# A change to a kernel

A Trainium2 kernel in raw Bass. Each change is traced through the code before it is run; then its result is given, and at the end why.

## The inputs

From the reference program:

~~~python
D_MODEL = 2048
BATCH = 1
SEQ = 256
DEPTH = 1
DEC_BATCH = 8
DEC_SEQ = 4
PAST_LEN = 2048
PAGE_SIZE = 128
A_HEADS = 8
A_DK = 128
A_DV = 128
A_KEY_WIDTH = A_HEADS * A_DK
A_WIDTH = A_HEADS * A_DV
HGRN_CHUNK = 64
B_HEADS = 16
B_KV_HEADS = 4
B_GROUP = B_HEADS // B_KV_HEADS
B_HD = 64
B_WIDTH = B_HEADS * B_HD
B_KV_WIDTH = B_KV_HEADS * B_HD
WINDOW = 128
ATTN_SCALE = 1.0 / math.sqrt(B_HD)
NEG_LOGIT = -1e30
LB_FLOOR = 1e-20
N_BUCKETS = 32
MAX_DISTANCE = 128
MIX_WIDTH = A_WIDTH + B_WIDTH
SPLIT_POINTS = (A_KEY_WIDTH,
                2 * A_KEY_WIDTH,
                2 * A_KEY_WIDTH + A_WIDTH,
                2 * A_KEY_WIDTH + 2 * A_WIDTH,
                2 * A_KEY_WIDTH + 2 * A_WIDTH + B_WIDTH,
                2 * A_KEY_WIDTH + 2 * A_WIDTH + B_WIDTH + B_KV_WIDTH)
IN_WIDTH = 2 * A_KEY_WIDTH + 2 * A_WIDTH + B_WIDTH + 2 * B_KV_WIDTH
D_FF = ((8 * D_MODEL // 3 + 255) // 256) * 256
RMS_EPS = 1e-6
_drawn_inputs = setup_inputs
def setup_inputs(seed: int = 0) -> dict:
    key = jax.random.key(seed)
    ks = jax.random.split(key, 20)
    w = min(WINDOW, PAST_LEN)
    def nrm(k, shape, scale):
        return scale * jax.random.normal(k, shape, jnp.float32)
    return {
        'x_prompt': nrm(ks[0], (BATCH, SEQ, D_MODEL), 1.0),
        'x_sample': nrm(ks[1], (DEC_BATCH, DEC_SEQ, D_MODEL), 1.0),
        'cache_k': nrm(ks[2], (DEPTH, DEC_BATCH, w, B_KV_HEADS, B_HD), 1.0),
        'cache_v': nrm(ks[3], (DEPTH, DEC_BATCH, w, B_KV_HEADS, B_HD), 1.0),
        'state_hgrn': nrm(ks[4], (DEPTH, DEC_BATCH, A_HEADS, A_DK, A_DV), 0.5),
        'norm_mix': 1.0 + nrm(ks[5], (DEPTH, D_MODEL), 0.02),
        'w_in': nrm(ks[6], (DEPTH, D_MODEL, IN_WIDTH), D_MODEL ** -0.5),
        'lower_bounds': 1.0 + nrm(ks[7], (DEPTH, A_KEY_WIDTH), 0.1),
        'hgrn_norm': 1.0 + nrm(ks[8], (DEPTH, A_DV), 0.02),
        'q_norm': 1.0 + nrm(ks[9], (DEPTH, B_HD), 0.02),
        'k_norm': 1.0 + nrm(ks[10], (DEPTH, B_HD), 0.02),
        'attn_sinks': nrm(ks[11], (DEPTH, B_HEADS), 0.5),
        'rel_bias_table': nrm(ks[12], (N_BUCKETS, B_HEADS), 0.5),
        'w_out': nrm(ks[13], (DEPTH, MIX_WIDTH, D_MODEL), MIX_WIDTH ** -0.5),
        'norm_ffn': 1.0 + nrm(ks[14], (DEPTH, D_MODEL), 0.02),
        'w_gate': nrm(ks[15], (DEPTH, D_MODEL, D_FF), D_MODEL ** -0.5),
        'w_up': nrm(ks[16], (DEPTH, D_MODEL, D_FF), D_MODEL ** -0.5),
        'w_down': nrm(ks[17], (DEPTH, D_FF, D_MODEL), D_FF ** -0.5),
    }
def setup_inputs(seed=0):
    import zlib
    import numpy as np
    out = dict(_drawn_inputs(seed))
    spreads = {}
    factors = {'hgrn_norm': 6.212, 'q_norm': 26.227, 'attn_sinks': 82.73, 'norm_ffn': 4.018}
    for name, (base, spread) in spreads.items():
        noise = np.random.default_rng([zlib.crc32(name.encode()), seed]).standard_normal(out[name].shape)
        drawn = base * np.exp(spread * noise) if base else spread * noise
        out[name] = __import__('jax').numpy.asarray(drawn.astype(out[name].dtype))
    for name, factor in factors.items():
        out[name] = (out[name] * factor).astype(out[name].dtype)
    return out
~~~

## The kernel

This version passes the check below. Parts that the changes do not touch are left out, as marked.

~~~python
import math
from contextlib import ExitStack
import numpy as np
import concourse.bass as bass
from concourse import mybir
F32 = mybir.dt.float32
F32R = mybir.dt.float32r
U8 = mybir.dt.uint8
ALU = mybir.AluOpType
ACT = mybir.ActivationFunctionType
AX = mybir.AxisListType
P = 128
D = 2048
KD = D // P
TP = 256
NB, LB = 8, 4
TS = NB * LB
T = TP + TS
NTT = 3
AH = 8
BH, KVH, G, HD = 16, 4, 4, 64
# ... lines 22 to 61 left out
def constants():
    ident = np.eye(P, dtype=np.float32)
# ... lines 64 to 68 left out
    own[np.arange(TS), np.arange(TS) // LB] = 1
    small = np.concatenate([ident, pair_win, whole_win, own], axis=1)
# ... lines 71 to 86 left out
def layer_kernel(nc, x_prompt, x_sample, cache_k, cache_v, state_hgrn, norm_mix, w_in, lower_bounds, hgrn_norm,
# ... lines 88 to 95 left out
    x_spill = nc.dram_tensor("x_spill", (P, KD * T), F32).ap()
    bias_rows = nc.dram_tensor("bias_rows", (BH, P, 384), F32).ap()
    with ExitStack() as ctx:
        def sb(name, shape, dt=F32):
            return ctx.enter_context(nc.sbuf_tensor(name, shape, dt))
        def sem(name):
            return ctx.enter_context(nc.semaphore(name))
# ... lines 103 to 105 left out
        act_h = sb("act_h", [P, KD, T], F32R)
        act_l = sb("act_l", [P, KD, T], F32R)
        mix_h = sb("mix_h", [P, 8, T], F32R)
        mix_l = sb("mix_l", [P, 8, T], F32R)
        reg_x = sb("reg_x", [P, KD * T])
        reg_qkf = sb("reg_qkf", [P, 3 * 8 * T])
        reg_g = sb("reg_g", [P, 8, T])
        reg_v = sb("reg_v", [P, 3072])
        reg_a = sb("reg_a", [P, 3072])
        reg_t = sb("reg_t", [P, 2016])
        small = sb("small", [P, 264])
        masks = sb("masks", [P, len(LEVELS) * P], U8)
        gains = sb("gains", [P, 2, KD])
# ... lines 119 to 122 left out
        ones = sb("ones", [P, P])
        ident = small[:, 0:128]
        pair_win = small[:, 128:192]
        whole_win = small[:, 192:256]
        own = small[0:TS, 256:264]
        xT = reg_x[:, :].rearrange("p (k t) -> p k t", k=KD)
        xtok = reg_qkf[:, 0:NTT * D].rearrange("p (j d) -> p j d", j=NTT)
        q_a = reg_qkf[:, 0:8 * T].rearrange("p (h t) -> p h t", h=AH)
# ... lines 131 to 136 stand in the diff
        scores = reg_a[:, 0:2048].rearrange("p (n h s) -> p n h s", n=2, h=G)
        bias_buf = [reg_a[:, 2048:3072].rearrange("p (h s) -> p h s", h=G),
                    reg_x[:, 0:1024].rearrange("p (h s) -> p h s", h=G)]
        probs_t = reg_x[:, 1024:2048].rearrange("p (b h t) -> p b h t", b=2, h=G)
        v_cache = reg_x[:, 2048:4096].rearrange("p (b c) -> p b c", b=NB)
        k_tok = reg_x[:, 4096:4608].rearrange("p (j c) -> p j c", j=2)
        NK = WIN + TS
        s_scores = reg_a[:, 0:NB * NK].rearrange("p (b s) -> p b s", b=NB)
        s_bias_new = reg_a[:, 1280:1536].rearrange("p (b s) -> p b s", b=NB)
        k_cache = [reg_a[:, 1536:2048].rearrange("p (n c) -> p n c", n=2),
                   reg_t[:, 576:1088].rearrange("p (n c) -> p n c", n=2)]
# ... lines 148 to 150 left out
        s_new_t = reg_t[0:TS, 576:1600].rearrange("p (b m) -> p b m", b=NB)
        s_out = reg_x[:, 640:896].rearrange("p (m t) -> p m t", m=8)
        s_bias = reg_t[:, 1600:1732]
        s_st = reg_t[:, 1732:1772].rearrange("p (n b) -> p n b", n=5)
        norm_rows = reg_t[0:32, 1152:1440]
# ... lines 156 to 160 left out
        masks_f = reg_v[:, 0:len(LEVELS) * P]
        v_a = reg_v[:, :].rearrange("p (j c) -> p j c", j=NTT)
        a_own = reg_a[:, 0:2048].rearrange("p (h j t) -> p h j t", h=AH, j=2)
        a_cross = reg_a[:, 2048:3072].rearrange("p (h t) -> p h t", h=AH)
        a_s = reg_t[0:TS, 1152:1408].rearrange("p (h t) -> p h t", h=AH)
        iT = tmp[:, 2:4, :]
        sig = tmp[:, 0:2, :]
        s0 = reg_x[:, 0:2048].rearrange("p (n b v) -> p n b v", n=2, b=NB)
        v_own = reg_x[0:TS, 2048:4096].rearrange("p (n b v) -> p n b v", n=2, b=NB)
        kt_s = reg_x[0:TS, 4096:4352].rearrange("p (n k) -> p n k", n=2)
        kt_p = reg_t[:, 1408:1920].rearrange("p (n j k) -> p n j k", n=2, j=2)
        st_p = reg_t[:, 576:832].rearrange("p (n v) -> p n v", n=2)
        h_rows = reg_t[0:32, 1408:1696]
# ... lines 174 to 180 stand in the diff
        raw_in = [sem(f"raw_in{i}") for i in range(RAW)]
        high_done = sem("high_done")
        low_done = sem("low_done")
        unit_done = sem("unit_done")
        ones_set = sem("ones_set")
        dve_seq = sem("dve_seq")
# ... lines 187 to 194 stand in the diff
        acth_done = sem("acth_done")
        actl_done = sem("actl_done")
        spilled = sem("spilled")
        reloaded = sem("reloaded")
        qkv_done = sem("qkv_done")
# ... lines 200 to 316 left out
        def ffn_walk(eng, gate_up, down):
# ... lines 318 to 321 left out
                gate_up(2 * j + 2, 2)
                down(2 * j + 1, 1)
                gate_up(2 * j + 3, 3)
                down(2 * j + 2, 2)
            gate_up(NCH - 1, NCH - 1)
            down(NCH - 2, NCH - 2)
# ... lines 328 to 336 stand in the diff
                sp.dma_start(raw[:, slot % RAW, :].rearrange("p (k c) -> p k c", k=k), src)\
                    .then_inc(raw_in[slot % RAW], 16)
            for s in range(S_O):
                load(s, s, win_v[:, :, IN_COLS[s]:IN_COLS[s] + P], KD)
            for s in range(S_O, S_FFN):
                half, m = divmod(s - S_O, 8)
                rows = slice(8, 16) if half == 0 else slice(0, 8)
                load(s, s, wout_v[:, rows, 2 * P * m:2 * P * (m + 1)], 8)
            def gate_up(c, cs):
                for i in range(GU):
                    src = (wg_v if i % 2 == 0 else wu_v)[:, :, bass.ds(c * (FC * P) + P * (i // 2), P)]
                    load(gu_slab(c) + i, gu_slab(cs) + i, src, KD)
# ... lines 349 to 353 left out
            ffn_walk(sp, gate_up, down)
            for q in range(4):
                cols = slice(512 * q, 512 * q + 512)
                sp.wait_ge(yt_copied_a, 2 * q + 2)
                sp.wait_ge(yt_copied_v, q + 1)
                for j in range(2):
                    sp.dma_start(y_prompt[0, P * j:P * j + P, cols], xtok[:, j, cols]).then_inc(y_out, 16)
                sp.dma_start(y_sample.rearrange("b l d -> (b l) d")[:, cols], xtok[0:TS, 2, cols]).then_inc(y_out, 16)
            sp.wait_ge(y_out, 16 * 12)
        @block.gpsimd
        def _(pool):
            nc.gpsimd.memset(ones[:], 1.0).then_inc(ones_set, 1)
            pool.dma_start(masks_f, c_masks).then_inc(early_in, 16)
            with nc.allow_non_contiguous_dma(reason="gains, a few KB"):
                pool.dma_start(gains[:, 0, :], norm_mix.rearrange("o (k p) -> p (o k)", p=P)).then_inc(consts_in, 16)
                pool.dma_start(gains[:, 1, :], norm_ffn.rearrange("o (k p) -> p (o k)", p=P)).then_inc(consts_in, 16)
                for half in range(2):
                    rows = slice(HD * half, HD * half + HD)
                    pool.dma_start(head_g[rows, 0:1], q_norm.rearrange("o d -> d o")).then_inc(consts_in, 16)
                    pool.dma_start(head_g[rows, 1:2], k_norm.rearrange("o d -> d o")).then_inc(consts_in, 16)
# ... lines 374 to 376 left out
                pool.dma_start(early, c_early).then_inc(early_in, 16)
                pool.dma_start(table[0:N_BUCKETS, :], rel_bias_table).then_inc(early_in, 16)
                pool.dma_start(sink_col, attn_sinks.rearrange("o h -> h o")).then_inc(early_in, 16)
# ... lines 380 to 382 left out
            pool.wait_ge(xt_copied, KD)
            pool.dma_start(x_spill, reg_x[:, :]).then_inc(spilled, 16)
            pool.wait_ge(small_in, 16)
            nc.gpsimd.tensor_copy(head_rows.rearrange("p (c d) -> p c d", d=HD),
                                  ident[0:32, 0:20].unsqueeze(2).broadcast_to([32, 20, HD])).then_inc(rows_spread, 1)
# ... lines 388 to 406 left out
            for n in range(2 * KVH):
# ... lines 408 to 413 left out
                nc.gpsimd.tensor_tensor(sc, sc, st[:, n % 2, 4, :].unsqueeze(2).broadcast_to([P, G, width]),
                                        ALU.mult).then_inc(sc_probs, 1)
# ... lines 416 to 420 left out
                rows = slice(LB * n, LB * n + LB)
# ... lines 422 to 446 left out
            for h in range(AH):
# ... lines 448 to 450 left out
                nc.gpsimd.tensor_tensor(
                    v_own[:, h % 2], v_a[0:TS, 2, P * h:P * h + P].unsqueeze(1).broadcast_to([TS, NB, P]),
                    own.unsqueeze(2).broadcast_to([TS, NB, P]), ALU.mult).then_inc(v_owned, 1)
# ... lines 454 to 472 left out
            for m in range(KD):
# ... lines 474 to 476 left out
                nc.gpsimd.tensor_tensor(tmp[:, 1 if m else 0, :], xT[:, m, :], xT[:, m, :], ALU.mult)\
                    .then_inc(sq2_done, 1)
                if m:
                    pool.wait_ge(sq2_done, 2 * m)
                    nc.gpsimd.tensor_tensor(tmp[:, 0, :], tmp[:, 0, :], tmp[:, 1, :], ALU.add).then_inc(sq2_done, 1)
            pool.wait_ge(outs, 16 * n_outs[0])
        @block.scalar
        def _(act):
            seq = [0]
            def link(ins):
                seq[0] += 1
                ins.then_inc(act_seq, 1)
                act.wait_ge(act_seq, seq[0])
            def high(s, slot, units):
                act.wait_ge(raw_in[slot % RAW], 16 * ((s - slot % RAW) // RAW + 1) if isinstance(s, int) else
                            raw_count(s, slot))
# ... lines 493 to 512 stand in the diff
            def evacuate(s):
                act.wait_ge(unit_done, s + 1)
                ps = acc[s % 4][:, 0:T]
                if s < S_F:
                    if s < 8:
                        dst = reg_g[:, s, :]
# ... lines 519 to 521 left out
                    if s < 10:
                        if s >= 2:
                            act.wait_ge(qk_ssq, s - 1)
                        nc.scalar.activation(tmp[:, s % 2, :], ps, ACT.Square).then_inc(qk_sq, 1)
                    nc.scalar.activation(dst, ps, ACT.Copy).then_inc(qkv_done, 1)
# ... lines 527 to 535 left out
                elif s < S_G:
# ... lines 537 to 541 left out
                    nc.scalar.activation(iT[:, h % 2, :], ps, ACT.Copy).then_inc(i_copied, 1)
# ... lines 543 to 547 left out
            def k_halves():
                act.wait_ge(qk_normed, 2)
                for k in range(KVH):
                    src = kvT[HD * (k % 2):HD * (k % 2) + HD, k // 2, :]
                    for half in range(2):
                        nc.scalar.activation(k_both[HD * half:HD * half + HD, k, :], src, ACT.Copy)\
                            .then_inc(k_copied, 1)
            def token_major():
                act.wait_ge(vk_t, 1)
                nc.scalar.activation(v_tok[:, 0:2, :], mx[:, 0, :].rearrange("p (j c) -> p j c", j=2), ACT.Copy)\
# ... lines 558 to 560 left out
                nc.scalar.activation(k_tok[:, 0, :], mx[:, 2, 0:256], ACT.Copy)
                nc.scalar.activation(v_tok[0:TS, 2, :], mx[0:TS, 1, 0:256], ACT.Copy).then_inc(vk_tok, 1)
                nc.scalar.activation(k_tok[0:TS, 1, :], mx[0:TS, 1, 256:512], ACT.Copy).then_inc(vk_tok, 1)
            def exps(n):
# ... lines 565 to 568 left out
                for h in range(G):
                    sc = scores[:, n % 2, h, cols]
                    ins = nc.scalar.activation(sc, sc, ACT.Exp, bias=st[:, n % 2, 1, h:h + 1],
                                               accum_out=st[:, n % 2, 3, h:h + 1])
# ... lines 573 to 582 left out
            def out_high(n):
                k, j = divmod(n, 2)
                act.wait_ge(pv_done, n + 1)
                nc.scalar.activation(mix_h[:, 2 * k:2 * k + 2, P * j:P * j + P],
                                     mx[:, 2, 0:256].rearrange("p (m t) -> p m t", m=2), ACT.Copy).then_inc(mixh_done, 1)
            def q_to_rows():
# ... lines 589 to 596 left out
                for n in range(2):
                    nc.scalar.activation(kT_cache[:, n, :, WIN:NK], kvT[:, 0:2, TP:T], ACT.Copy).then_inc(kn_copied, 1)
            def s_exps():
                act.wait_ge(ss_max, 1)
                nc.scalar.activation(s_st[:, 2, :], s_st[:, 2, :], ACT.Exp)
                for b in range(NB):
                    ins = nc.scalar.activation(s_scores[:, b, :], s_scores[:, b, :], ACT.Exp,
                                               bias=s_st[:, 1, b:b + 1], accum_out=s_st[:, 3, b:b + 1])
                ins.then_inc(ss_exp, 1)
            def s_probs_copy(n):
                act.wait_ge(sp_t, n + 1)
                nc.scalar.activation(s_probs_t[:, 4 * n:4 * n + 4, :],
                                     mx[:, 2 * n, :].rearrange("p (b m) -> p b m", b=4), ACT.Copy)
                nc.scalar.activation(s_new_t[:, 4 * n:4 * n + 4, :],
                                     mx[0:TS, 2 * n + 1, :].rearrange("p (b m) -> p b m", b=4), ACT.Copy)\
                    .then_inc(sp_copied, 1)
            def s_out_copy():
# ... lines 614 to 616 left out
                for g in range(G):
                    ins = nc.scalar.activation(dst[HD * (g % 2):HD * (g % 2) + HD, :, g // 2],
                                               src[:, :, :, LB * g:LB * g + LB], ACT.Copy)
                ins.then_inc(so_copied, 1)
                act.wait_ge(so_copied, 1)
                nc.scalar.activation(mix_h[:, :, TP:T], s_out, ACT.Copy).then_inc(so_copied, 1)
            def v_copy(h):
# ... lines 624 to 626 left out
                nc.scalar.activation(v_a[:, 0:2, P * h:P * h + P],
                                     mx[:, 0, 0:256].rearrange("p (j c) -> p j c", j=2), ACT.Copy)
                nc.scalar.activation(v_a[0:TS, 2, P * h:P * h + P], mx[0:TS, 0, 256:384], ACT.Copy)\
                    .then_inc(v_tokd, 1)
            def sampled_copies(h):
# ... lines 632 to 634 left out
                nc.scalar.activation(kt_s[:, h % 2, :], mx[0:TS, 1, 128:256], ACT.Copy).then_inc(kt_copied, 1)
                nc.scalar.activation(q_a[:, h, TP:T], mx[:, 1, 0:TS], ACT.Copy).then_inc(sm_oc, 1)
            def prompt_out_copy(h):
                act.wait_ge(po_done, h + 1)
                nc.scalar.activation(q_a[:, h, 0:TP], mx[:, h % 2, 0:TP], ACT.Copy).then_inc(po_copied, 1)
            def prompt_state_copies(i):
                act.wait_ge(ktp_done, i + 1)
                nc.scalar.activation(kt_p, mx[:, 2, :].rearrange("p (n j k) -> p n j k", n=2, j=2), ACT.Copy)\
# ... lines 643 to 646 left out
                nc.scalar.activation(st_p, mx[:, 3, 0:256].rearrange("p (n v) -> p n v", n=2), ACT.Copy)\
                    .then_inc(ps_copied, 1)
            def h_squares(heads):
# ... lines 650 to 652 left out
                for h in heads:
                    if h >= 2:
                        act.wait_ge(h_ssq, h - 1)
                    nc.scalar.activation(sig[:, h % 2, :], q_a[:, h, :], ACT.Square).then_inc(h_sq, 1)
            def h_high(heads):
                for h in heads:
                    act.wait_ge(h_gated, h + 1)
                    nc.scalar.activation(act_h[:, h, :], q_a[:, h, :], ACT.Copy).then_inc(hh_done, 1)
            def x2_high(m):
                act.wait_ge(x_added, 17 + m)
                if m == 8:
                    act.wait_ge(unit_done, U_FFN)
                nc.scalar.activation(act_h[:, x2_place(m), :], xT[:, m, :], ACT.Copy, scale=gains[:, 1, m:m + 1])\
                    .then_inc(xgh_done, 1)
# ... lines 667 to 676 stand in the diff
            for s in range(S_FFN):
                if 0 <= s - S_AT < 8:
                    high(s - 1 + WH, s - 1 + WH, units_through(s - 1))
                if 0 <= s - S_AT - 2 < 8:
                    out_high(s - S_AT - 2)
# ... lines 682 to 686 left out
                if s == S_QKN - 1:
                    root(2, norm_rows)
# ... lines 689 to 712 left out
                if s == S_HN + 1:
                    h_squares(range(6, 8))
                    root(3, h_rows)
# ... lines 716 to 728 left out
            for m in range(8, KD):
                x2_high(m)
            high(S_FFN - 1 + WH, S_FFN - 1 + WH, U_FFN)
            root(4, rstd2)
            def gate_up(c, cs):
                for i in range(GU):
                    t, up = divmod(i, 2)
                    n = c * FC + t
                    if not up:
                        act.wait_ge(gate_scaled, n + 1)
                        nc.scalar.activation(tmp[:, 2 + t % 2, :], tmp[:, t % 2, :], ACT.Silu).then_inc(gate_silu, 1)
                    else:
                        act.wait_ge(inner_done, n + 1)
                        nc.scalar.activation(mix_h[:, FC * (cs % 2) + t, :], tmp[:, 4 + t % 2, :], ACT.Copy)\
# ... lines 743 to 751 left out
            def y_copies(q):
                act.wait_ge(yt_done, q + 1)
                for j in (0, 2):
                    rows = P if j < 2 else TS
                    nc.scalar.activation(xtok[0:rows, j, 512 * q:512 * q + 512], mx[0:rows, j, :], ACT.Copy)\
# ... lines 757 to 761 left out
        def _(dve):
            seq = [0]
            def link(ins):
                seq[0] += 1
                ins.then_inc(dve_seq, 1)
                dve.wait_ge(dve_seq, seq[0])
            def low(s, slot, units):
                dve.wait_ge(high_done, s + 1)
                if units is not None:
                    dve.wait_ge(unit_done, units)
                nc.vector.tensor_tensor(wl[:, slot % WL, :], raw[:, slot % RAW, :], wh[:, slot % WH, :].bitcast(F32),
                                        ALU.subtract).then_inc(low_done, 1)
            def mean_square(rows, ps, width, n):
# ... lines 775 to 800 stand in the diff
                nc.vector.tensor_tensor(d, x, r, ALU.subtract).then_inc(lb_sub, 1)
                dve.wait_ge(lb_exp, 1)
                link(nc.vector.reciprocal(r, e))
                link(nc.vector.tensor_tensor(e, e, r, ALU.mult))
                link(nc.vector.tensor_tensor(e, e, e, ALU.subtract))
                link(nc.vector.tensor_scalar(x, e, LB_FLOOR, None, ALU.max))
                link(nc.vector.tensor_scalar(d, e, -1.0, 1.0, ALU.mult, ALU.add))
# ... lines 808 to 810 left out
            def bias_of_rows():
# ... lines 812 to 814 left out
                link(nc.vector.tensor_scalar(head_g[:, 0:1], head_g[:, 0:1], SCALE, None, ALU.mult))
                nc.vector.tensor_copy(masks[:, :], masks_f).then_inc(masks_done, 1)
            def evacuate(s):
                ps = acc[s % 4][:, 0:T]
                if S_F <= s < S_Q:
                    h = s - S_F
                    dve.wait_ge(f_sig, h + 1)
                    nc.vector.tensor_scalar(f_a[:, h, :], f_a[:, h, :], lbs[:, 1, h:h + 1], lbs[:, 0, h:h + 1],
                                            ALU.mult, ALU.add)
                    nc.vector.tensor_scalar(k_a[:, h, :], k_a[:, h, :], lbs[:, 1, h:h + 1], None, ALU.mult)\
                        .then_inc(k_made, 1)
                elif S_Q <= s < S_I:
                    h = s - S_Q
                    dve.wait_ge(q_sig, h + 1)
                    nc.vector.tensor_tensor(q_a[:, h, :], ps, sig[:, h % 2, :], ALU.mult).then_inc(q_made, 1)
                elif S_G <= s < S_O:
                    h = s - S_G
                    dve.wait_ge(g_sig, h + 1)
                    nc.vector.tensor_tensor(reg_g[:, h, :], ps, sig[:, h % 2, :], ALU.mult).then_inc(g_made, 1)
            def qk_rows():
                dve.wait_ge(qk_ssq, 10)
                mean_square(norm_rows, mx[0:32, 0, 0:T], HD, 2)
                nc.vector.reciprocal(norm_rows, norm_rows).then_inc(rows_done, 1)
            def qk_norm():
                for n in range(10):
                    i = KEYS_FIRST[n]
                    dst = reg_g[:, i, :] if i < 8 else kvT[:, i - 8, :]
                    g = head_g[:, 0:1] if i < 8 else head_g[:, 1:2]
                    dve.wait_ge(qk_bc, n + 1)
                    nc.vector.scalar_tensor_tensor(out=dst, in0=dst, scalar=g, in1=mx[:, 1 + n % 3, 0:T],
                                                   op0=ALU.mult, op1=ALU.mult).then_inc(qk_normed, 1)
            def softmax_front(n):
# ... lines 847 to 858 left out
                link(nc.vector.tensor_reduce(st[:, n % 2, 0, :], sc, AX.X, ALU.max))
                sk = sinks[:, G * k:G * k + G].rearrange("p (gg par) -> p par gg", par=2)
                mx4 = st[:, n % 2, 0, :].rearrange("p (par gg) -> p par gg", par=2)
                link(nc.vector.tensor_tensor(mx4, mx4, sk, ALU.max))
                nc.vector.tensor_tensor(es.rearrange("p (par gg) -> p par gg", par=2), sk, mx4, ALU.subtract)
                nc.vector.tensor_scalar(mneg, st[:, n % 2, 0, :], -1.0, None, ALU.mult).then_inc(sc_max, 1)
            def softmax_back(n):
                dve.wait_ge(sc_exp, n + 1)
                link(nc.vector.tensor_tensor(st[:, n % 2, 3, :], st[:, n % 2, 3, :], st[:, n % 2, 2, :], ALU.add))
                nc.vector.reciprocal(st[:, n % 2, 4, :], st[:, n % 2, 3, :]).then_inc(sc_inv, 1)
            def out_low(n):
                k, j = divmod(n, 2)
                dve.wait_ge(mixh_done, n + 1)
                nc.vector.tensor_tensor(mix_l[:, 2 * k:2 * k + 2, P * j:P * j + P],
                                        mx[:, 2, 0:256].rearrange("p (m t) -> p m t", m=2),
                                        mix_h[:, 2 * k:2 * k + 2, P * j:P * j + P].bitcast(F32),
                                        ALU.subtract).then_inc(mixl_done, 1)
# ... lines 876 to 906 left out
            def s_softmax_back():
# ... lines 908 to 910 left out
                nc.vector.tensor_tensor(s_scores, s_scores, s_st[:, 4, :].unsqueeze(2).broadcast_to([P, NB, NK]),
                                        ALU.mult).then_inc(ss_probs, 1)
# ... lines 913 to 947 left out
            def level_up(lv):
                n = LEVELS[lv]
                if lv == 0:
                    nc.vector.tensor_tensor(reg_qkf[:, 0:8 * T], reg_qkf[:, 0:8 * T], reg_qkf[:, 16 * T:24 * T],
                                            ALU.mult).then_inc(lv_next, 1)
# ... lines 953 to 965 left out
                nc.vector.tensor_tensor(fl, fl, fr, ALU.mult).then_inc(lv_next, 1)
# ... lines 967 to 971 left out
            def cross_copy():
# ... lines 973 to 977 left out
                nc.vector.tensor_tensor(k_a[:, :, 0:P], k_a[:, :, 0:P], f_a[:, :, P:P + 1].broadcast_to([P, AH, P]),
                                        ALU.mult).then_inc(lv_next, 1)
            def new_states(h):
                dve.wait_ge(s0_in[h % 2], 16 * (h // 2 + 1))
                for half in range(2):
                    dve.wait_ge(sm_st, 2 * h + half + 1)
                    for b in range(4 * half, 4 * half + 4):
                        s = s0[:, h % 2, b, :]
                        ins = nc.vector.scalar_tensor_tensor(
# ... lines 987 to 989 left out
            def h_norm_rows():
# ... lines 991 to 993 left out
                nc.vector.reciprocal(h_rows, h_rows).then_inc(h_rowsd, 1)
            def h_out(heads):
                def gate(h):
                    dve.wait_ge(h_normed, h + 1)
                    nc.vector.tensor_tensor(q_a[:, h, :], q_a[:, h, :], reg_g[:, h, :], ALU.mult).then_inc(h_gated, 1)
                def lows(h):
                    dve.wait_ge(hh_done, h + 1)
                    nc.vector.tensor_tensor(act_l[:, h, :], q_a[:, h, :], act_h[:, h, :].bitcast(F32),
                                            ALU.subtract).then_inc(hl_done, 1)
# ... lines 1003 to 1019 left out
            def x2_low(m):
                dve.wait_ge(xgh_done, m + 1)
                nc.vector.scalar_tensor_tensor(out=act_l[:, x2_place(m), :], in0=xT[:, m, :],
                                               scalar=gains[:, 1, m:m + 1],
                                               in1=act_h[:, x2_place(m), :].bitcast(F32),
                                               op0=ALU.mult, op1=ALU.subtract).then_inc(xgl_done, 1)
# ... lines 1026 to 1028 left out
            for s in range(S_FFN):
# ... lines 1030 to 1081 left out
                if not (S_SM <= s < S_SM + AH or s == S_FFN - 1):
                    low(s + WL, s + WL, units_through(s))
            for m in range(8, KD):
                x2_low(m)
            low(S_FFN - 1 + WL, S_FFN - 1 + WL, U_FFN)
            dve.wait_ge(ssq2_done, 1)
            mean_square(rstd2, mx[:, 0, 0:T], D, 4)
            nc.vector.reciprocal(rstd2, rstd2).then_inc(rstd2_done, 1)
            dve.wait_ge(rstd2_done, 1)
            def gate_up(c, cs):
                for i in range(GU):
                    t, up = divmod(i, 2)
                    n = c * FC + t
                    ps = acc[bank_gu(cs, i)][:, 0:T]
                    dve.wait_ge(unit_done, units_ffn(c, i, False))
                    if not up:
                        if not (isinstance(c, int) and c == 0 and t < 2):
                            dve.wait_ge(gate_silu, n - 1)
                        nc.vector.tensor_tensor(tmp[:, t % 2, :], ps, rstd2, ALU.mult).then_inc(gate_scaled, 1)
                        dve.wait_ge(gate_silu, n + 1)
                        nc.vector.tensor_tensor(tmp[:, 2 + t % 2, :], tmp[:, 2 + t % 2, :], rstd2, ALU.mult)\
                            .then_inc(gate_ready, 1)
                    else:
# ... lines 1105 to 1107 left out
                        nc.vector.tensor_tensor(tmp[:, 4 + t % 2, :], ps, tmp[:, 2 + t % 2, :], ALU.mult)\
# ... lines 1109 to 1111 left out
                        nc.vector.tensor_tensor(mix_l[:, slot, :], tmp[:, 4 + t % 2, :],
                                                mix_h[:, slot, :].bitcast(F32), ALU.subtract)\
                            .then_inc(innerl_done, 1)
                    ahead(gu_slab(c) + i, gu_slab(cs) + i, units_ffn(c, i, False))
            def ahead(s, slot, units):
                if isinstance(s, int) and s + WL >= N_SLABS:
                    return
                low(s + WL, slot + WL, units)
            def y_copy(q):
                dve.wait_ge(yt_done, q + 1)
                nc.vector.tensor_copy(xtok[:, 1, 512 * q:512 * q + 512], mx[:, 1, :]).then_inc(yt_copied_v, 1)
            def down(c, cs):
                for i in range(DN):
                    if i and isinstance(c, int) and c == NCH - 1:
                        y_copy(i - 1)
                    for n in range(4):
# ... lines 1128 to 1131 left out
                        nc.vector.tensor_tensor(xT[:, m, :], acc[n][:, 0:T], xT[:, m, :], ALU.add)\
                            .then_inc(down_added, 1)
                    ahead(dn_slab(c) + i, dn_slab(cs) + i, units_ffn(c, i, True))
            ffn_walk(dve, gate_up, down)
            y_copy(3)
        @block.tensor
        def _(pe):
# ... lines 1139 to 1162 stand in the diff
                mm(mx[0:BH, 3, 0:384], table[:, :], early[0:33, 0:384], start=True, stop=True).then_inc(lut_done, 1)
            def bias_of_rows():
                pe.wait_ge(lut_copied, 1)
                for l in range(LB):
                    mm(mx[:, 2, 0:132], early[0:BH, 384 + P * l:384 + P * l + P], by_dist[:, 127 - l:127 - l + 132],
                       start=(l == 0), stop=(l == LB - 1))
                for l in range(LB):
                    ins = mm(mx[:, 2, 132:133], early[0:BH, 384 + P * l:384 + P * l + P], sink_col,
                             start=(l == 0), stop=(l == LB - 1))
                ins.then_inc(lut_done, 1)
            def passes(bank, slot, k, cols, a_hi, a_lo, between, place=lambda i: i):
                w_h = wh[:, slot % WH, :].rearrange("p (k c) -> p k c", k=k)
                w_l = wl[:, slot % WL, :].rearrange("p (k c) -> p k c", k=k)
                out = acc[bank][:, 0:T]
                for i in range(k):
                    mm(out, w_h[:, i, cols], a_hi[:, place(i), :], start=(i == 0), stop=False)
                    mm(out, w_h[:, i, cols], a_lo[:, place(i), :], start=False, stop=False)
                between()
                for i in range(k):
                    ins = mm(out, w_l[:, i, cols], a_hi[:, place(i), :], start=False, stop=(i == k - 1))
                ins.then_inc(unit_done, 1)
            def passes_as_they_come(bank, slot, high_sem, low_sem, between, place=lambda i: i):
                w_h = wh[:, slot % WH, :].rearrange("p (k c) -> p k c", k=KD)
                w_l = wl[:, slot % WL, :].rearrange("p (k c) -> p k c", k=KD)
                out = acc[bank][:, 0:T]
                for i in range(KD):
                    pe.wait_ge(high_sem, i + 1)
                    mm(out, w_h[:, i, :], act_h[:, place(i), :], start=(i == 0), stop=False)
                between()
                for i in range(KD):
                    mm(out, w_l[:, i, :], act_h[:, place(i), :], start=False, stop=False)
                for i in range(KD):
                    pe.wait_ge(low_sem, i + 1)
                    ins = mm(out, w_h[:, i, :], act_l[:, place(i), :], start=False, stop=(i == KD - 1))
                ins.then_inc(unit_done, 1)
            def qk_squares(i):
                pe.wait_ge(qk_sq, i + 1)
                mm(mx[0:32, 0, 0:T], pair_win[:, 32 - 2 * i:64 - 2 * i], tmp[:, i % 2, :],
                   start=(i == 0), stop=(i == 9)).then_inc(qk_ssq, 1)
            def qk_broadcast():
                pe.wait_ge(rows_done, 1)
                pe.wait_ge(rows_spread, 1)
                for n in range(10):
# ... lines 1206 to 1208 left out
                    mm(mx[:, 1 + n % 3, 0:T], head_rows[:, P * i:P * i + P], norm_rows, start=True, stop=True)\
                        .then_inc(qk_bc, 1)
            def token_major():
                pe.wait_ge(qkv_done, 12)
                for c in range(2):
                    for j in range(2):
                        ins = nc.tensor.transpose(mx[:, 0, 256 * j + P * c:256 * j + P * c + P],
                                                  kvT[:, 2 + c, P * j:P * j + P], ident)
                ins.then_inc(vk_t, 1)
                pe.wait_ge(qk_normed, 10)
                for c in range(2):
                    nc.tensor.transpose(mx[0:TS, 1, P * c:P * c + P], kvT[:, 2 + c, TP:T], ident)
                    nc.tensor.transpose(mx[0:TS, 1, 256 + P * c:256 + P * c + P], kvT[:, c, TP:T], ident)
                    ins = nc.tensor.transpose(mx[:, 2, P * c:P * c + P], kvT[:, c, P:TP], ident)
# ... lines 1223 to 1356 left out
            def v_transpose(h):
                levels_kept(S_VT + h, 0)
                pe.wait_ge(i_copied, h + 1)
                for j in range(NTT):
                    rows = P if j < 2 else TS
# ... lines 1362 to 1421 left out
            def h_broadcast(heads):
                pe.wait_ge(h_rowsd, 1)
                pe.wait_ge(ps_copied, AH // 2)
                for h in heads:
                    if h >= 3:
                        pe.wait_ge(h_normed, h - 2)
                    mm(mx[:, 1 + h % 3, 0:T], ident[0:32, 2 * h:2 * h + 1].broadcast_to([32, P]), h_rows, start=True, stop=True).then_inc(h_bc, 1)
            def x2_ssq():
                pe.wait_ge(sq2_done, 2 * KD - 1)
                mm(mx[:, 0, 0:T], ones[:, :], tmp[:, 0, :], start=True, stop=True).then_inc(ssq2_done, 1)
# ... lines 1432 to 1477 left out
                    prompt_states(s - S_PS)
                if s in (S_HN, S_HN + 1):
                    h_squares(range(4 * (s - S_HN) + 2, 4 * (s - S_HN) + 4))
                if s in (S_HN + 2, S_HN + 3):
                    h_broadcast(range(4 * (s - S_HN - 2) + 2, 4 * (s - S_HN - 2) + 4))
# ... lines 1483 to 1489 stand in the diff
                    pe.wait_ge(f_sig, p - S_F + 1)
                elif p < S_I:
                    pe.wait_ge(q_made, p - S_Q + 1)
                elif p < S_G:
                    pe.wait_ge(i_copied, p - S_I + 1)
# ... lines 1495 to 1498 left out
            for s in range(S_FFN):
# ... lines 1500 to 1504 left out
                if s < S_O:
# ... lines 1506 to 1509 left out
                    if s == 0:
                        passes_as_they_come(0, 0, acth_done, actl_done, between)
                    else:
                        passes(s % 4, s, KD, slice(0, P), act_h, act_l, between)
                else:
# ... lines 1515 to 1519 left out
                    for n in range(2):
                        u = U_O + 2 * (s - S_O) + n
                        unit_free(u)
                        a_hi, a_lo = (act_h, act_l) if hgrn else (mix_h, mix_l)
# ... lines 1524 to 1527 left out
            def gate_up(c, cs):
                for i in range(GU):
# ... lines 1530 to 1549 left out
                    else:
                        passes(bank, gu_slab(cs) + i, KD, slice(0, P), act_h, act_l, between, x2_place)
            def y_group(q):
# ... lines 1553 to 1556 left out
                for j in range(NTT):
                    rows = P if j < 2 else TS
# ... lines 1559 to 1618 left out
~~~

## The check

Each version is built for the chip and then run in the instruction-level simulator with its race detector on. The run must end, and the outputs must be finite and agree with the reference within bounds. A version can fail by a data race, a semaphore race, a deadlock, NaN or inf, wrong values, a read of memory that it has not written, or a refusal by the build. The simulator fills memory that was never written with NaN and refuses most reads of bytes that still belong to an earlier tile. The race detector takes semaphore waits and drains, with what follows from them, as order. Queue order serves between TensorE's matmuls and transposes, except in the row-tile case below; on another engine it does not order a compute instruction's write after an earlier compute instruction's read, whatever the distance. It also counts as data races, when nothing orders them, two engines on one PSUM bank and 32-partition quadrant, reads included; two matmuls from different row tiles of one tiling mode into one bank and quadrant; and two Pool instructions in which different Q7 cores both read or both write the same 16 partitions, the cores being counted from each operand's start partition. A wait on an engine's compute instruction covers its earlier compute instructions. Most reads of SBUF or PSUM bytes last written under another tensor's name are refused, padding included.

## Change 1, to the kernel above

~~~diff
--- before.py
+++ after.py
@@ -131,6 +131,14 @@
         k_a = reg_qkf[:, 8 * T:16 * T].rearrange("p (h t) -> p h t", h=AH)
         f_a = reg_qkf[:, 16 * T:24 * T].rearrange("p (h t) -> p h t", h=AH)
         tmp = reg_t[:, :].rearrange("p (n t) -> p n t", t=T)
+        x_ssq = reg_t[:, 1728 - 288:1728 - 288 + NTT]
+        rms_diag = reg_t[:, 0:NTT * P].rearrange("p (j t) -> p j t", j=NTT)
+        def xn(k):
+            if k < 8:
+                return reg_g[:, k, :]
+            if k < 15:
+                return reg_v[:, 1024 + T * (k - 8):1024 + T * (k - 7)]
+            return tmp[:, 2, :]
         kvT = reg_v[:, 0:1152].rearrange("p (c t) -> p c t", c=4)
         k_both = reg_v[:, 1152:2304].rearrange("p (k t) -> p k t", k=KVH)
         v_tok = reg_v[:, 2304:3072].rearrange("p (j c) -> p j c", j=NTT)
@@ -174,7 +182,7 @@
         rstd2 = tmp[:, 6, :]
         acc = [ctx.enter_context(nc.psum_tensor(f"acc{i}", [P, 512], F32)) for i in range(4)]
         mx = ctx.enter_context(nc.psum_tensor("mx", [P, 4, 512], F32))
-        x_in = sem("x_in")
+        x_in = [sem(f"x_in{j}") for j in range(NTT)]
         consts_in = sem("consts_in")
         small_in = sem("small_in")
         early_in = sem("early_in")
@@ -187,8 +195,11 @@
         act_seq = sem("act_seq")
         xt_done = sem("xt_done")
         xt_copied = sem("xt_copied")
-        sq_done = sem("sq_done")
+        ssq_zero = sem("ssq_zero")
         ssq_done = sem("ssq_done")
+        diag_made = sem("diag_made")
+        rms_spread = sem("rms_spread")
+        rms_copied = sem("rms_copied")
         ms_done = sem("ms_done")
         rt_done = sem("rt_done")
         xn_done = sem("xn_done")
@@ -328,9 +339,9 @@
             down(NCH - 1, NCH - 1)
         @block.sync
         def _(sp):
+            sp.dma_start(xtok[0:TS, 2, :], x_sample.rearrange("b l d -> (b l) d")).then_inc(x_in[2], 16)
             for j in range(2):
-                sp.dma_start(xtok[:, j, :], x_prompt[0, P * j:P * j + P, :]).then_inc(x_in, 16)
-            sp.dma_start(xtok[0:TS, 2, :], x_sample.rearrange("b l d -> (b l) d")).then_inc(x_in, 16)
+                sp.dma_start(xtok[:, j, :], x_prompt[0, P * j:P * j + P, :]).then_inc(x_in[j], 16)
             def load(s, slot, src, k):
                 if not (isinstance(s, int) and s < RAW):
                     sp.wait_ge(low_done, s - RAW + 1)
@@ -493,20 +504,22 @@
                 if units is not None:
                     act.wait_ge(unit_done, units)
                 nc.scalar.activation(wh[:, slot % WH, :], raw[:, slot % RAW, :], ACT.Copy).then_inc(high_done, 1)
-            def x_tiles():
-                for k in range(KD):
-                    act.wait_ge(xt_done, k + 1)
-                    nc.scalar.activation(xT[:, k, :], mx[:, k % 4, 0:T], ACT.Copy).then_inc(xt_copied, 1)
-                    if k >= 2:
-                        act.wait_ge(ssq_done, k - 1)
-                    nc.scalar.activation(tmp[:, k % 2, :], mx[:, k % 4, 0:T], ACT.Square).then_inc(sq_done, 1)
+            def x_squares():
+                act.wait_ge(ssq_zero, 1)
+                for j in (2, 0, 1):
+                    rows = P if j < 2 else TS
+                    act.wait_ge(x_in[j], 16)
+                    nc.scalar.activation(reg_g[0:rows, :, :].rearrange("p h t -> p (h t)")[:, 0:D], xtok[0:rows, j, :],
+                                         ACT.Square, accum_out=x_ssq[0:rows, j:j + 1]).then_inc(ssq_done, 1)
+            def x_tile(k):
+                act.wait_ge(xt_done, k + 1)
+                nc.scalar.activation(xT[:, k, :], mx[:, k % 4, 0:T], ACT.Copy).then_inc(xt_copied, 1)
             def root(n, rows):
                 act.wait_ge(ms_done, n)
                 nc.scalar.activation(rows, rows, ACT.Sqrt).then_inc(rt_done, 1)
-            def x_high():
-                for k in range(KD):
-                    act.wait_ge(xn_done, k + 1)
-                    nc.scalar.activation(act_h[:, k, :], tmp[:, 2 + k % 4, :], ACT.Copy).then_inc(acth_done, 1)
+            def x_high(k):
+                act.wait_ge(xn_done, k + 1)
+                nc.scalar.activation(act_h[:, k, :], xn(k), ACT.Copy).then_inc(acth_done, 1)
             def lower_bound():
                 act.wait_ge(lb_sub, 1)
                 nc.scalar.activation(lbs[:, 2, :], lbs[:, 1, :], ACT.Exp).then_inc(lb_exp, 1)
@@ -667,10 +680,17 @@
             def raw_count(s, slot):
                 return (s - slot % RAW) * 16 // RAW + 16
             act.dma_start(small[:, :], c_small).then_inc(small_in, 16)
-            x_tiles()
-            root(1, tmp[:, 6, :])
+            x_squares()
+            for k in range(4):
+                x_tile(k)
+            root(1, x_ssq)
+            for k in range(4, 8):
+                x_tile(k)
             high(0, 0, None)
-            x_high()
+            for k in range(KD):
+                if k < KD - 8:
+                    x_tile(k + 8)
+                x_high(k)
             lower_bound()
             high(1, 1, None)
             high(2, 2, None)
@@ -775,26 +795,28 @@
                 nc.vector.tensor_scalar(rows, ps, 1.0 / width, EPS, ALU.mult, ALU.add).then_inc(ms_done, 1)
                 dve.wait_ge(rt_done, n)
             def norm1():
-                dve.wait_ge(ssq_done, KD)
-                mean_square(tmp[:, 6, :], acc[0][:, 0:T], D, 1)
-                link(nc.vector.reciprocal(tmp[:, 6, :], tmp[:, 6, :]))
+                nc.vector.memset(x_ssq, 0.0).then_inc(ssq_zero, 1)
+                dve.wait_ge(ssq_done, NTT)
+                mean_square(x_ssq, x_ssq, D, 1)
+                link(nc.vector.reciprocal(x_ssq, x_ssq))
+                dve.wait_ge(small_in, 16)
+                for j in range(NTT):
+                    nc.vector.tensor_scalar(rms_diag[:, j, :], ident, x_ssq[:, j:j + 1], None, ALU.mult)\
+                        .then_inc(diag_made, 1)
+                dve.wait_ge(rms_spread, 1)
+                nc.vector.tensor_copy(tmp[:, 6, :], acc[0][:, 0:T]).then_inc(rms_copied, 1)
+                dve.wait_ge(rms_copied, 1)
                 dve.wait_ge(consts_in, 16 * 9)
-                def xn_low(k):
+                dve.wait_ge(early_in, 64)
+                for k in range(KD):
+                    dve.wait_ge(xt_copied, k + 1)
+                    nc.vector.scalar_tensor_tensor(out=xn(k), in0=xT[:, k, :], scalar=gains[:, 0, k:k + 1],
+                                                   in1=tmp[:, 6, :], op0=ALU.mult, op1=ALU.mult).then_inc(xn_done, 1)
+                low(0, 0, None)
+                for k in range(KD):
                     dve.wait_ge(acth_done, k + 1)
-                    nc.vector.tensor_tensor(act_l[:, k, :], tmp[:, 2 + k % 4, :], act_h[:, k, :].bitcast(F32),
-                                            ALU.subtract).then_inc(actl_done, 1)
-                for k in range(KD):
-                    if k >= 4:
-                        dve.wait_ge(actl_done, k - 3)
-                    nc.vector.scalar_tensor_tensor(out=tmp[:, 2 + k % 4, :], in0=xT[:, k, :],
-                                                   scalar=gains[:, 0, k:k + 1], in1=tmp[:, 6, :],
-                                                   op0=ALU.mult, op1=ALU.mult).then_inc(xn_done, 1)
-                    if k >= 2:
-                        xn_low(k - 2)
-                    if k == 5:
-                        low(0, 0, None)
-                xn_low(KD - 2)
-                xn_low(KD - 1)
+                    nc.vector.tensor_tensor(act_l[:, k, :], xn(k), act_h[:, k, :].bitcast(F32), ALU.subtract)\
+                        .then_inc(actl_done, 1)
             def lower_bound():
                 x, d, e, r = (lbs[:, n, :] for n in range(4))
                 link(nc.vector.tensor_copy(r, x))
@@ -1139,24 +1161,26 @@
             mm = nc.tensor.matmul
             def x_transpose(k):
                 if k >= 4:
-                    pe.wait_ge(sq_done, k - 3)
+                    pe.wait_ge(xt_copied, k - 3)
                 for j in range(NTT):
                     rows = P if j < 2 else TS
                     ins = nc.tensor.transpose(mx[:, k % 4, P * j:P * j + rows], xtok[0:rows, j, P * k:P * k + P],
                                               ident[0:rows, 0:rows])
                 ins.then_inc(xt_done, 1)
-            def x_ssq(k):
-                pe.wait_ge(sq_done, k + 1)
-                mm(acc[0][:, 0:T], ones[:, :], tmp[:, k % 2, :], start=(k == 0), stop=(k == KD - 1))\
-                    .then_inc(ssq_done, 1)
-            pe.wait_ge(x_in, 48)
+            def spread_rms():
+                for j in range(NTT):
+                    rows = P if j < 2 else TS
+                    pe.wait_ge(diag_made, j + 1)
+                    ins = mm(acc[0][:, P * j:P * j + rows], ones[:, :], rms_diag[:, j, 0:rows], start=True, stop=True)
+                ins.then_inc(rms_spread, 1)
+            for j in range(NTT):
+                pe.wait_ge(x_in[j], 16)
             pe.wait_ge(small_in, 16)
             pe.wait_ge(ones_set, 1)
-            for k in range(KD + 2):
-                if k < KD:
-                    x_transpose(k)
-                if k >= 2:
-                    x_ssq(k - 2)
+            for k in range(KD):
+                x_transpose(k)
+                if k == 7:
+                    spread_rms()
             def bias_by_distance():
                 pe.wait_ge(early_in, 64)
                 pe.wait_ge(at_zero, 1)
@@ -1483,7 +1507,7 @@
             def unit_free(u):
                 p = u - 4
                 if p < 0:
-                    pe.wait_ge(ms_done, 1) if u == 0 else None
+                    pe.wait_ge(rms_copied, 1) if u == 0 else None
                 elif p < S_F:
                     pe.wait_ge(qkv_done, p + 1)
                 elif p < S_Q:
~~~

### Trace

1. The diff in order.
 - Views: `x_ssq` = `reg_t` columns 1440:1443, `rms_diag` = `reg_t` 0:384, and `xn(k)` in `reg_g`, `reg_v` or `tmp[:, 2]`.
 - Semaphores: `x_in` becomes three. `sq_done` goes. `ssq_zero`, `diag_made`, `rms_spread` and `rms_copied` come.
 - Sync: the sample tile loads first, each tile on its own semaphore.
 - Scalar: `x_squares` sums squares of `xtok` with `reg_g` as scratch. `x_tile(k)` and `x_high(k)` are interleaved, and `root(1)` works on `x_ssq`.
 - Vector: memset, root, three diagonals, copy of `acc[0]` to `tmp[:, 6]`, an `early_in` wait, 16 `xn` writes, `low(0)`, 16 `act_l` writes.
 - TensorE: transposes wait on `xt_copied`, `spread_rms` writes `acc[0]` after k=7, and unit 0 waits on `rms_copied`.

2. Extents. T=288, so `reg_g` holds 2304 columns and the scratch takes 2048. `xn(0..7)` fills 0:2304 of `reg_g`. `xn(8)` is `reg_v` 1024:1312 and `xn(14)` is 2752:3040, inside 3072. `xn(15)` is `reg_t` 576:864. `rms_diag` ends at 384 and `x_ssq` lies in slot 5 (1440:1728). `tmp[:, 6]` starts at 1728. None of these live ranges meet.

3. Does `xn` overwrite the masks? `masks_f` is `reg_v[:, 0:len(LEVELS)*P]`. The length of LEVELS is left out. Seven halvings of 128 would give 896, below 1024. The added `dve.wait_ge(early_in, 64)` covers arrival of all four early DMAs, but would not protect their contents. The views of `early`, `table` and `by_dist` are left out, so no overlap is shown.

4. Who writes `x_ssq` before its reads? The memset writes 128x3, then `ssq_zero` releases Scalar. Squares for j=2 write rows 0:32 of column 2, and rows 32:128 stay 0. `dve.wait_ge(ssq_done, 3)` covers all three. `mean_square` gives ssq/2048+EPS with `ms_done`=1. `root(1, x_ssq)` takes the root, `rt_done`=1 follows, and the reciprocal is linked. Idle rows become about 1000, which is finite.

5. Values of the spread. For j=0, `ones` transposed times diag(r) puts r[t] in every partition of columns 0:128. j=1 fills 128:256. j=2 uses `rms_diag[:, 2, 0:32]`, where idle rows hold ident zeros times 1000, hence 0, and fills 256:288. Each matmul has `start=True`. Per the Trainium skill's PSUM page this clears bits, not data, and no later matmul accumulates into these groups, so all 288 columns survive. Operands are F32 in SBUF with the output in one bank.

6. Three Squares on Scalar write the same `reg_g` columns with no wait on one another. Is that a race? They are writes after writes, in j order 2, 0, 1, and nobody reads the scratch. The Trainium skill gives Scalar a strict FIFO. The check names only a write after an earlier read as unordered by such a queue. Some doubt remains about write after write. Vector's `xn` writes to `reg_g` come after `ssq_done` 3, which orders them behind all three.

7. Deadlock by hand. TensorE needs all `x_in`, `small_in` and `ones_set`. Transposes 0..3 run free, k=4 needs `xt_copied` 1 and k=7 needs 4. Scalar supplies those four before `root(1)`. `root(1)` needs only Vector after `ssq_done` 3, with no PE part. Scalar then copies tiles 4..7. After transpose 7, PE waits `diag_made` 1, 2, 3, which Vector gives after `rt_done` 1. Vector waits `rms_spread`, which PE gives.

8. Middle and last trips. At k=0 Scalar does `x_tile(8)`, needing transpose 8, whose own wait is `xt_copied` 5. Then `x_high(0)` needs `xn_done` 1. At k=7 come `x_tile(15)` and `x_high(7)`, while k=15 does only `x_high`. All 16 `xn` precede `low(0)`, which needs `high_done` 1, issued before the loop. Vector never waits on `acth_done` before its `xn` are done. No cycle appears. The three pool lines 374-376 before the early DMAs are left out; on the printed lines those DMAs wait for nothing.

9. The removed ring waits. `actl_done` k-3 guarded four `tmp` slots, and now each k has its own place. `xt_copied` k-3 replaces `sq_done` k-3. The only remaining reader of `mx[:, k%4]` is the copy, so reuse of each bank is ordered.

10. The tail wait of TensorE also went: `x_ssq(15)` waited `sq_done` 16, while now transpose 15 waits only `xt_copied` 12. `bias_by_distance` then writes `mx[0:BH, 3]`, which tile 15 used. Can it run before the Scalar copy of tile 15? Its call is left out. If it is called through `between()` at slab 0 or later, `passes_as_they_come` has waited `acth_done` 16. `x_high(15)` follows `x_tile(15)` on Scalar, and a wait on a compute instruction covers its engine's earlier compute instructions, so the bank is free. A call ahead of the loop would depend on `at_zero`, whose setter is unseen.

11. `acc[0]`: Vector reads it after `rms_spread`, and unit 0 waits `rms_copied` 1. The copy is also waited before `tmp[:, 6]` is read. Closed by those two lines.

12. Later users of the borrowed places. Scalar evacuates unit 0 into `reg_g[:, 0, :]` after `unit_done` 1. That unit required `actl_done` 16, hence every Vector read of `xn`, and `acth_done` 16, hence Scalar's own reads. `kvT` writes are later still, and the `tmp[:, s % 2]` writes also come after `unit_done` 1. The diagonals were read before `rms_spread`, and that chain also reaches `unit_done`. `xtok` reads by Scalar's squares are ordered in front of `reg_qkf` evacuation through the same chain.

13. New operands. Square with `accum_out` on `[rows, 1]` F32 in SBUF has the form used in `exps`. The pointer scalar `x_ssq[:, j:j+1]` starts at partition 0 like the rest. The `acc[0]` copy has one PSUM input. All are legal.

14. Weighing. The riskiest new access is the reuse of `mx` bank 3 after transpose 15. It closes by `pe.wait_ge(high_sem, i + 1)` up to 16 if the bias work sits in `between`. Next is the repeated scratch write. Values, counts and lifetimes agree on every printed line, so a pass is the forecast, with the unseen aliases and call site as the residue.

Verdict before the run: it passes the check (chance of passing: 70 in 100).

### Result

The version failed with a data race.

~~~text
RaceCondition: Single-core race (core 0)
WRITE(reg_g) without proper synchronization with prior op WRITE(reg_g) which is Activation instruction #2, but this WRITE is only synchronized with Activation instructions through #0.
Prior Instruction I-732 : ACT Activation wait:S[x_in2]>=16 out=[dt.float32@reg_g_set:[[2304, 32], [1, 2048]], dt.float32@reg_t_set+1442:[[2016, 32], [1, 1]]] in=[dt.float32@reg_qkf_set+4096:[[6912, 32], [1, 2048]], 0, 1, 0] func=ActivationFunctionType.Square  update:S[ssq_done]++1
Current Instruction I-734 : ACT Activation wait:S[x_in0]>=16 out=[dt.float32@reg_g_set:[[2304, 128], [1, 2048]], dt.float32@reg_t_set+1440:[[2016, 128], [1, 1]]] in=[dt.float32@reg_qkf_set:[[6912, 128], [1, 2048]], 0, 1, 0] func=ActivationFunctionType.Square  update:S[ssq_done]++1
~~~

## Trying a fix

The message pairs two writes of `reg_g` by Scalar: I-732, the j=2 Square after `x_in2`, on 32 rows, and I-734, the j=0 Square after `x_in0`, on 128 rows. Both put 2048 scratch columns at offset 0, so rows 0:32 meet; their sums, at 1442 and 1440, do not. The new `x_squares` loop waits only on `x_in[j]`, which orders a load and not the preceding Square: I-732 is Activation #2, and the current write is ordered through #0. Step 6 relied on Scalar's queue for this. The j=1 Square repeats the slip over the j=0 one. Each later Square needs its predecessor's completion, already counted by `ssq_done`: 1 before j=0, 2 before j=1. One wait in the loop covers both, keeps the single scratch area and needs no new semaphore.

~~~diff
--- before.py
+++ after.py
@@ -509,4 +509,6 @@
                 for j in (2, 0, 1):
                     rows = P if j < 2 else TS
+                    if j < 2:
+                        act.wait_ge(ssq_done, j + 1)
                     act.wait_ge(x_in[j], 16)
                     nc.scalar.activation(reg_g[0:rows, :, :].rearrange("p h t -> p (h t)")[:, 0:D], xtok[0:rows, j, :],
~~~

Order 2, 0, 1 makes `j + 1` equal 1 and then 2, exactly the Squares already issued, so each scratch write follows its predecessor's completion. Neither wait depends on another engine beyond that Square, so no cycle arises, and Vector's total of `NTT` is unchanged. What remains is what the first fault could hide: the left-out views beside `xn`, and the unseen call that reuses `mx` bank 3 after transpose 15. A pass is likely. Chance of passing: 80 in 100.

The patched version passed the check.

The run confirms that ordering the three Squares was enough for this check; the patched version was not run on a chip. The patch cures the fault: each wait proves that the preceding Square has finished, which is real order between the writes. By the code it adds order and changes no output. The forecast's doubts, the left-out views beside `xn` and the reuse of `mx` bank 3, produced no failure.

## Why change 1 failed

The deciding rule comes from the check and the message: semaphore waits and drains make order, and Scalar's queue order did not count for two writes. Before the change, Squares alternated between two `tmp` slots, and `act.wait_ge(ssq_done, k - 1)` awaited TensorE's read of a slot, hence its earlier Square, before the next write there.

The scratch values are never read: each sum goes to its own column of `x_ssq`, and Vector's `xn` writes follow `dve.wait_ge(ssq_done, NTT)`. Even mixed scratch bytes would change no output, so by the code a chip run would give the same results (not run).

The trace in hindsight. Step 6 went wrong. It found the exact place, then let it go because the skill page calls Scalar's queue strict FIFO and because the check spells out only a write after an earlier read. FIFO is an order of issue. The check takes "semaphore waits and drains" as order and grants queue order between TensorE's matmuls and transposes, except in the row-tile case; nothing grants it to two Scalar writes. The printed waits, `ssq_zero` and `x_in[j]`, come from other producers, which showed before the run that no completion of a Square was awaited. That nobody reads the scratch bears on the values, not on the race rule.

Step 14 then ranked this place second, behind the reuse of `mx` bank 3, and forecast a pass.

Step 3 is loose: seven levels were supposed, not read. Step 10 left its call site open. The patched version keeps both of those places unchanged and passed, so neither is a fault under this check.

To carry over. When a change makes several instructions of one engine other than TensorE write the same bytes, check that a semaphore wait or a drain, directly or through what follows from it, puts the end of each write before the next one; under this check neither the queue order nor the lack of a reader replaces it.
